# A change to a kernel

A Trainium2 kernel in raw Bass. Each change is traced through the code before it is run; then its result is given, and at the end why.

## The inputs

From the reference program:

~~~python
D_MODEL = 1024
BATCH = 1
SEQ = 256
DEPTH = 2
CHUNK = 64
N_MIXERS = 2
N_SSD_LAYERS = (DEPTH + 1) // 2
N_ATTN_LAYERS = DEPTH // 2
EPS = 1e-6
SSD_EXPAND = 2
SSD_D_INNER = SSD_EXPAND * D_MODEL
SSD_HEAD_DIM = 64
SSD_HEADS = SSD_D_INNER // SSD_HEAD_DIM
SSD_GROUPS = 4
SSD_HEADS_PER_GROUP = SSD_HEADS // SSD_GROUPS
SSD_STATE = 128
SSD_CONV = 4
SSD_CONV_CH = SSD_D_INNER + 2 * SSD_GROUPS * SSD_STATE
SSD_IN = SSD_D_INNER + SSD_CONV_CH + SSD_HEADS
ATTN_HEADS = 8
ATTN_HEAD_DIM = D_MODEL // ATTN_HEADS // 2
ATTN_V_DIM = 2 * ATTN_HEAD_DIM
ATTN_IN = 3 * D_MODEL
ROPE_THETA = 500000.0
ROPE_DIM = ATTN_HEAD_DIM // 4
Q_BLOCK = 128
D_FF = 2816
FFN_CONV = 3
N_A = DEPTH // 2
N_B = DEPTH - N_A
MEM_LEN = 256
MEM_HEADS = 4
MEM_HEAD_DIM = D_MODEL // 8
MEM_WIDTH = MEM_HEADS * MEM_HEAD_DIM
CONV_DIM = D_MODEL
CONV_WIDTH = 3
FOX_HEADS = 8
FOX_HEAD_DIM = D_MODEL // FOX_HEADS
FOX_WIDTH = FOX_HEADS * FOX_HEAD_DIM
D_FF_2 = ((8 * D_MODEL // 3 + 255) // 256) * 256
def setup_inputs(seed=0):
    out = dict(first_inputs(seed))
    for name, value in second_inputs(seed + 1).items():
        if name != "x":
            out[name + "_2"] = value
    return out
def setup_inputs(seed=0):
    import zlib
    import numpy as np
    out = dict(_drawn_inputs(seed))
    spreads = {}
    factors = {'ssd_conv_b': 2.775,
     'attn_q_norm_g': 2.885,
     'attn_k_norm_g': 2.957,
     'attn_lk1': 3.189,
     'attn_lk2': 5.004,
     'attn_subln_g': 3.048,
     'ffn_conv_b': 3.653,
     'ffn_norm_2': 4.304,
     'mix_norm_2': 2.909,
     'mem_norm_2': 8.0,
     'kv_norm_2': 8.0,
     'final_norm_2': 2.731}
    for name, (base, spread) in spreads.items():
        noise = np.random.default_rng([zlib.crc32(name.encode()), seed]).standard_normal(out[name].shape)
        drawn = base * np.exp(spread * noise) if base else spread * noise
        out[name] = __import__('jax').numpy.asarray(drawn.astype(out[name].dtype))
    for name, factor in factors.items():
        out[name] = (out[name] * factor).astype(out[name].dtype)
    return out
~~~

## The kernel

This version passes the check below. Parts that the changes do not touch are left out, as marked.

~~~python
import math
from contextlib import ExitStack, contextmanager
import numpy as np
import concourse.bass as bass
from concourse import mybir
F32 = mybir.dt.float32
F32R = mybir.dt.float32r
I32 = mybir.dt.int32
ACT = mybir.ActivationFunctionType
ALU = mybir.AluOpType
AX_X = mybir.AxisListType.X
P = 128
T = 256
TH = T // P
# ... lines 15 to 20 left out
GATE_PARTS = (6, 7, 7, 7, 5)
OUT_TILES = (5, 5, 6)
# ... lines 23 to 26 left out
ROW_RING = 4
KV_PARTS = (4, 3) * 8
# ... lines 29 to 32 left out
JOINT_UPS = (3, 3, 2, 2, 2, 2, 2, 2, 2, 2, 2)
# ... lines 34 to 36 left out
JOINT_KEYS = {1: (0, 1), 4: (2, 3)}
SSD_INNER, SSD_GROUPS, SSD_STATE, SSD_HEADS, SSD_HD, SSD_TAPS = 2048, 4, 128, 32, 64, 4
# ... lines 39 to 44 stand in the diff
FT = FF // P
FU = FT // 2
# ... lines 47 to 49 left out
MEM_HEADS, FOX_HEADS = 4, 8
MASKED = -3.0e38
# ... lines 52 to 57 stand in the diff
    def value(self, ahead=0):
        v = (self.n + ahead) * self.step
        return v if self.loop is None else v + self.loop * (self.per * self.step)
    def plus(self):
        self.n += 1
        return self.step
    def next(self, n=1):
        self.n += n
        return self.value()
# ... lines 67 to 71 left out
        self.eng, self.sem, self.all = eng, sem, {}
# ... lines 73 to 142 left out
def build_program(nc, A, out):
    with ExitStack() as ctx:
# ... lines 145 to 159 left out
        proj = sb("proj", [P, 40, T])
# ... lines 161 to 167 left out
        ident = sb("ident", [P, P])
# ... lines 169 to 182 left out
        S = sb("scratch", [P, 7168])
        def scr(at, *shape):
            n = int(np.prod(shape))
            assert at + n <= 7168
            v = S[:, at:at + n]
            if len(shape) == 1:
                return v
            names = "abc"[:len(shape)]
            return v.rearrange("p (" + " ".join(names) + ") -> p " + " ".join(names),
                               **{names[i]: shape[i] for i in range(1, len(shape))})
        ps = ctx.enter_context(nc.psum_tensor("ps", [P, 8, 512], F32))
        STAT, FFN_STAT = 7, 3
        mem_squares, mem_partial = proj[:, 24:32, :], proj[:, 32, :]
        squares = scr(0, DK, T)
        partial = scr(2048, T)
        f_in = scr(2304, 2, 2, T)
        f_out = scr(3328, 2, 2, T)
        hidden = scr(4352, 2, T)
        conv_in, conv_out = proj[:, 8:10, :], proj[:, 10:12, :]
        last_conv_out = proj[:, 12:14, :]
        ssd_sp = [proj[:, 12:14, :].rearrange("p k t -> p (k t)")[:, 64 * i:64 * i + 64].rearrange("p (a n) -> p a n", a=TH)
                  for i in range(8)]
        ssd_small_sum, ssd_rows = proj[:, 14, :], proj[:, 15, :]
# ... lines 206 to 223 stand in the diff
        sp = [scr(5632 + 64 * i, TH, 32) for i in range(8)]
        v_tok = scr(0, TH, 1024)
        s_buf = [scr(2048 + 512 * i, 2, T) for i in range(2)]
        p_buf = [scr(3072 + 512 * i, 2, T) for i in range(2)]
        probs = [scr(4096 + 256 * i, T) for i in range(2)]
        probs_t = [scr(4608 + 256 * i, T) for i in range(2)]
        tiny = [scr(5120 + 16 * i, 8, 2) for i in range(2)]
        neg_cum = scr(5376, T)
        key_rows = [mem_k[:, 0, :, :], mem_v[:, 0, :, :].rearrange("p a n -> p (a n)").rearrange("p (h t) -> p h t", t=T)]
        first_rows = scr(5632, FOX_HEADS, P)
        qk_sq = [scr(2304 + 512 * i, 2, T) for i in range(3)]
        qk_rn = [scr(3840 + 512 * i, 2, T) for i in range(3)]
        second_q = [scr(5632 + 512 * i, 2, T) for i in range(3)] + [proj[:, 38:40, :]]
# ... lines 237 to 245 left out
        def rows(ap, n):
            return ap.unsqueeze(1).broadcast_to([P, n, ap.shape[-1]])
        def each(ap, n):
            return ap.unsqueeze(2).broadcast_to([P, ap.shape[-1], n])
        def flat(ap):
            return ap.rearrange("p k t -> p (k t)")
        def bank(b, n=2):
            return ps[:, b, :].rearrange("p (k t) -> p k t", k=n)
# ... lines 254 to 277 left out
        def y_bank(p):
            return 4 if p % 2 else 7
# ... lines 280 to 414 left out
        def _(pool):
# ... lines 416 to 443 left out
            pool.wait_ge(sem("turned"), TURNED_BEFORE_DIFF)
# ... lines 445 to 447 left out
        def _(pe):
            mm = nc.tensor.matmul
            c = Counts(pe, sem)
            bank_free = c("bank_free")
# ... lines 452 to 471 left out
            mask_ready = c("mask_ready")
# ... lines 473 to 493 left out
            small_ready = c("small_ready")
# ... lines 495 to 506 stand in the diff
            y_squares = c("y_squares")
# ... lines 508 to 556 left out
            def down_unit(first=False, last=False, ms=range(DK), begin=True, end=True):
# ... lines 558 to 563 left out
                for m in ms:
                    o = ps[:, m // 2, (m % 2) * T:(m % 2 + 1) * T]
                    for k in range(2):
                        hi, lo = wh[:, k, m * P:(m + 1) * P], wl[:, k, m * P:(m + 1) * P]
                        mm(o, hi, act_hi[:, s, k, :], start=(first and k == 0 and m % 2 == 0), stop=False,
                           skip_group_check=True)
# ... lines 570 to 653 left out
            def turn_tiles(b, blocks):
                for j, t in enumerate(blocks):
                    last = nc.tensor.transpose(ps[:, b, j * P:(j + 1) * P], t, ident[:])
                last.then_inc(turned.sem, turned.plus())
# ... lines 658 to 675 left out
            def turn_b():
                pe.wait_ge(in_ready.sem, in_ready.next(4))
                turn_tiles(0, [proj[:, 32 + g, 0:P] for g in range(SSD_GROUPS)])
                for a in range(TH):
                    for g in range(SSD_GROUPS):
                        tok = slice(a * P, (a + 1) * P)
                        last = mm(ps[:, 1 + a, g * P:(g + 1) * P], proj[:, 32 + g, tok], proj[:, 36 + g, tok],
                                  start=True, stop=True)
                last.then_inc(cb_done.sem, cb_done.plus())
            def decay_sums():
                pe.wait_ge(dA_ready.sem, dA_ready.next())
                mm(ps[:, STAT, 0:64], upper[:], dA, start=True, stop=True)
                mm(ps[:, STAT, 64:96], ones[:], dA[:, 0:32], start=True, stop=True)
                for a in range(TH):
                    last = mm(ps[0:SSD_HEADS, STAT, T + a * P:T + (a + 1) * P], dA[:, 32 * a:32 * a + 32], upper[:],
                              start=True, stop=True)
                last.then_inc(cumsum_done.sem, cumsum_done.plus())
# ... lines 693 to 721 stand in the diff
                        return
# ... lines 723 to 728 stand in the diff
                            pe.wait_ge(evacuated.sem, evacuated.value())
                        m = t % DK
                        down_unit(first=(t < DK), ms=range(m, m + 1), begin=(m == 0), end=(m == DK - 1))
                def square_sum(g):
# ... lines 733 to 735 left out
                    for j in range(4):
                        last = mm(ps[:, 5, 0:T], ones[:], group_squares[g][:, j, :], start=(j == 0), stop=(j == 3))
                    last.then_inc(group_sum.sem, group_sum.plus())
                for t in range(SSD_STEPS):
# ... lines 740 to 744 left out
                    if t % 2 == 0 and g + 1 < SSD_GROUPS:
                        pe.wait_ge(in_ready.sem, in_ready.next(2))
                        turn_x(g + 1, 0, 6)
                        if t == 4:
# ... lines 749 to 759 stand in the diff
                for _ in range(3):
                    down_unit()
# ... lines 762 to 856 left out
            pe.wait_ge(bank_free.sem, bank_free.next())
            turn_x(0, 1, 0)
# ... lines 859 to 867 stand in the diff
            def qk_sum(j):
# ... lines 869 to 871 left out
                mm(ps[:, j % 2, :], half_ones[:], flat(qk_sq[j % 3]), start=True,
                   stop=True).then_inc(qk_summed.sem, qk_summed.plus())
            def turn_value(b, first_bank):
                for a in range(TH):
# ... lines 876 to 879 left out
            turn_input(mem_flat.rearrange("p (a n) -> p a n", a=TH))
            for n in range(2, 12):
                up_unit()
                if n == 2:
                    pe.wait_ge(bank_free.sem, bank_free.next(4))
# ... lines 885 to 898 left out
            def o_sum(i):
                pe.wait_ge(o_squares.sem, o_squares.next())
                mm(ps[:, 6, :], ones[:], flat(o_sq[i]), start=True, stop=True).then_inc(o_summed.sem, o_summed.plus())
            def diff_step(t):
                part = sum(KV_PARTS[:t])
# ... lines 904 to 920 left out
            pe.wait_ge(bank_free.sem, bank_free.next(2))
# ... lines 922 to 955 left out
            def query_parts(t):
                part = sum(JOINT_UPS[:t])
# ... lines 958 to 986 left out
        def _(act):
# ... lines 988 to 1026 left out
            qk_rstd = c("qk_rstd")
            qk_rotated = c("qk_rotated")
# ... lines 1029 to 1038 stand in the diff
            setup_read = c("setup_read")
            z_ready = c("z_ready")
# ... lines 1041 to 1052 left out
            state_ready = c("state_ready")
# ... lines 1054 to 1056 left out
            turned = c("turned")
# ... lines 1058 to 1071 left out
            def split(s):
                act.wait_ge(landed[s].sem, landed[s].next())
                f(w_hi[:, s, :], raw[:, s, :], ACT.Copy).then_inc(hi_split.sem, hi_split.plus())
# ... lines 1075 to 1117 left out
            def inverse_root(dst, src, scale):
                f(dst, src, ACT.Ln, bias=eps_col, scale=scale).then_inc(step.sem, step.plus())
                act.wait_ge(step.sem, step.value())
                return f(dst, dst, ACT.Exp, scale=-0.5)
            def copy_low(w, b):
                f(f_in[:, w, :, :], low_part(b), ACT.Copy).then_inc(low_copied.sem, low_copied.plus())
# ... lines 1124 to 1147 left out
            def feed(src, j, s):
                f(act_hi[:, s, :, :], src[:, 2 * j:2 * j + 2, :],
                  ACT.Copy).then_inc(act_hi_made.sem, act_hi_made.plus())
# ... lines 1151 to 1162 left out
            def ffn(conv=None, ahead=True):
# ... lines 1164 to 1194 left out
                def give(s):
                    act.wait_ge(hidden_ready.sem, hidden_ready.next())
                    f(act_hi[:, s, :, :], hidden, ACT.Copy).then_inc(act_hi_made.sem, act_hi_made.plus())
# ... lines 1198 to 1224 left out
            def softmax_attention(kinds, between=lambda n: None):
# ... lines 1226 to 1242 left out
                def copy_turned(n):
# ... lines 1244 to 1246 left out
                    f(probs_t[n % 2][:, 0:nk], ps[:, turned_bank(kind), 0:nk],
                      ACT.Copy).then_inc(probs_copied.sem, probs_copied.plus())
                def copy_out(n):
                    kind, h, _ = steps[n]
                    act.wait_ge(out_done.sem, out_done.next())
                    f(proj[:, attention(kind)[2] + h, :], ps[:, 7, 0:T], ACT.Copy).then_inc(out_read.sem, out_read.plus())
# ... lines 1253 to 1265 left out
            def copy_values(turned_before, by_token):
                turned.n = turned_before
                for i in range(4):
                    act.wait_ge(turned.sem, turned.next())
                    a, b = (i // 2, i % 2) if by_token else (i % 2, i // 2)
                    f(v_tok[:, a, 512 * b:512 * b + 512], ps[:, 3 + i if by_token else a, :],
                      ACT.Copy).then_inc(values_copied.sem, values_copied.plus())
            def softplus(sp=sp):
# ... lines 1274 to 1277 left out
                f(sp[2], sp[1], ACT.Exp, scale=-1.0).then_inc(sp_exp.sem, sp_exp.plus())
                act.wait_ge(sp_one.sem, sp_one.next())
                f(sp[4], sp[3], ACT.Ln).then_inc(sp_ln.sem, sp_ln.plus())
            def small_weights():
                act.wait_ge(small_landed.sem, small_landed.next())
                f(small_hi[:], small_raw[:], ACT.Copy).then_inc(small_hi_made.sem, small_hi_made.plus())
# ... lines 1284 to 1310 left out
            def take_input(b):
                if b >= 2:
                    act.wait_ge(turned.sem, b + 2)
                    f(x[:, 2 * b:2 * b + 2, :], bank(b), ACT.Copy).then_inc(x_ready.sem, 1)
# ... lines 1315 to 1333 left out
            def load_rows(p):
                act.dma_start(decay_rows[p % ROW_RING],
                              row_store[2 * p:2 * p + 2, :].unsqueeze(0).broadcast_to([P, 2, T])).then_inc(
                    rows_landed[p % ROW_RING].sem, rows_landed[p % ROW_RING].plus())
            def exps(p):
                act.wait_ge(seg_ready.sem, seg_ready.next())
                for q in range(2):
                    for a in range(TH):
# ... lines 1342 to 1355 stand in the diff
            for i, (kind, j) in enumerate(SSD_ORDER):
                if kind == "xbc":
# ... lines 1358 to 1360 left out
                if i == 6:
                    softplus(ssd_sp)
# ... lines 1363 to 1369 stand in the diff
                elif i == 10:
# ... lines 1371 to 1377 stand in the diff
                    state_copy(0, 1)
# ... lines 1379 to 1383 left out
            def group_root(g):
                rs = group_rs[g % 3]
                act.wait_ge(group_sum.sem, group_sum.next())
                f(rs, ps[:, 5, 0:T], ACT.Ln, bias=eps_col,
                  scale=1.0 / (SSD_INNER // SSD_GROUPS)).then_inc(step.sem, step.plus())
                act.wait_ge(step.sem, step.value())
# ... lines 1390 to 1395 stand in the diff
            def feed_out(i):
                act.wait_ge(source_ready.sem, source_ready.next())
# ... lines 1398 to 1417 stand in the diff
                    for j in GATE_ACTIVE[t]:
# ... lines 1419 to 1421 left out
            for j in range(1, 7):
# ... lines 1423 to 1426 left out
                if j < 5:
                    feed_out(j + 3)
# ... lines 1429 to 1433 left out
            def qk_root(j):
# ... lines 1435 to 1438 left out
                f(qk_rn[j % 3], qk_rn[j % 3], ACT.Exp, scale=-0.5).then_inc(qk_rstd.sem, qk_rstd.plus())
            def part_queries(j):
                act.wait_ge(qk_rotated.sem, qk_rotated.next())
                q = proj[:, 2 * j:2 * j + 2, :]
                f(second_q[j], q, ACT.Copy, scale=halves[:, 1:2]).then_inc(step.sem, step.plus())
                act.wait_ge(step.sem, step.value())
                f(q, q, ACT.Copy, scale=halves[:, 0:1]).then_inc(q_parted.sem, q_parted.plus())
            for n in range(11):
                one_unit(late=skip)
                if n == 2:
                    act.wait_ge(trig_in.sem, trig_in.next())
                    f(sin[:], scr(5632, T), ACT.Sin).then_inc(step.sem, step.plus())
                    f(cos[:], scr(5632, T), ACT.Sin, scale=0.5).then_inc(half_sin.sem, half_sin.plus())
                    logs_and_exps()
                    act.wait_ge(lam_in.sem, lam_in.next(2))
                    f(cols[:, 4:6], cols[:, 6:8], ACT.Exp).then_inc(lam_exp.sem, lam_exp.plus())
# ... lines 1455 to 1475 left out
            def o_root(i):
                act.wait_ge(o_summed.sem, o_summed.next())
                inverse_root(flat(o_rs[i]), ps[:, 6, :], 1.0 / P).then_inc(o_rstd.sem, o_rstd.plus())
# ... lines 1479 to 1526 left out
            f(small_hi[:, :, 0:FOX_HEADS], small_raw[:, :, 0:FOX_HEADS],
              ACT.Copy).then_inc(small_hi_made.sem, small_hi_made.plus())
# ... lines 1529 to 1567 left out
            inverse_root(cols[:, 8:10], ps[:, STAT, 0:TH], 1.0 / D).then_inc(rstd_ready.sem, rstd_ready.plus())
# ... lines 1569 to 1573 left out
        def _(dve):
            v = nc.vector
            tt, stt, ts = v.tensor_tensor, v.scalar_tensor_tensor, v.tensor_scalar
# ... lines 1577 to 1581 left out
            bank_free = c("bank_free")
# ... lines 1583 to 1619 left out
            mask_ready = c("mask_ready")
# ... lines 1621 to 1624 left out
            probs_ready = c("probs_ready")
            qk_normed = c("qk_normed")
# ... lines 1627 to 1635 stand in the diff
            setup_read = c("setup_read")
            shifted = c("shifted")
# ... lines 1638 to 1649 left out
            step = c("vec_step")
            su_done = c("su_done")
# ... lines 1652 to 1658 stand in the diff
            y_read = c("y_read")
            slot, unit = [0], [0]
            def f32(ap):
                return ap.bitcast(F32)
            def split_part(part):
                s, half = slot[0], slice(1024 * part, 1024 * part + 1024)
                if part == 0:
                    dve.wait_ge(hi_split.sem, hi_split.next())
                ins = tt(w_lo[:, s, half], raw[:, s, half], f32(w_hi[:, s, half]), ALU.subtract)
                if part:
# ... lines 1669 to 1671 left out
            def split(s):
                dve.wait_ge(hi_split.sem, hi_split.next())
                tt(w_lo[:, s, :], raw[:, s, :], f32(w_hi[:, s, :]),
                   ALU.subtract).then_inc(lo_split.sem, lo_split.plus())
# ... lines 1676 to 1705 left out
            def evacuate(dst, s):
                tt(dst, bank(4 + s), rows(rstd[:], 2), ALU.mult).then_inc(evacuated.sem, evacuated.plus())
# ... lines 1708 to 1710 left out
            def evacuate_narrow(w, b):
                tt(f_in[:, w, :, :], bank(b), rows(rstd[:], 2), ALU.mult).then_inc(evacuated.sem, evacuated.plus())
# ... lines 1713 to 1725 left out
            def residual(scale=1.0):
                def take(b):
                    dve.wait_ge(bank_summed.sem, bank_summed.next())
                    t = x[:, 2 * b:2 * b + 2, :]
                    stt(t, bank(b), scale, t, ALU.mult, ALU.add).then_inc(x_ready.sem, x_ready.plus())
# ... lines 1731 to 1737 left out
            def norm(gain, g0, take=None, stats=True, renew=True, src=x, sq=squares, total=partial,
                     ahead=False, wide=True):
                for b in range(5):
                    if take and b < 4:
                        take(b)
                    for k in (2 * b - 2, 2 * b - 1):
                        if gain and k >= 0:
                            dve.wait_ge(h_hi_made.sem, h_hi_made.next())
                            stt(h_lo[:, k, :], src[:, k, :], vcol(gain, g0 + k), f32(h_hi[:, k, :]),
                                ALU.mult, ALU.subtract).then_inc(h_ready.sem, h_ready.plus())
# ... lines 1748 to 1763 left out
            def feed(src, j, s):
                dve.wait_ge(act_hi_made.sem, act_hi_made.next())
                tt(act_lo[:, s, :, :], src[:, 2 * j:2 * j + 2, :], f32(act_hi[:, s, :, :]),
                   ALU.subtract).then_inc(hid_ready.sem, hid_ready.plus())
# ... lines 1768 to 1783 left out
            def ffn(conv=None, ahead=True):
# ... lines 1785 to 1826 left out
                def give(s):
                    dve.wait_ge(act_hi_made.sem, act_hi_made.next())
                    tt(act_lo[:, s, :, :], hidden, f32(act_hi[:, s, :, :]),
                       ALU.subtract).then_inc(hid_ready.sem, hid_ready.plus())
# ... lines 1831 to 1859 left out
            def copy_values(dst, b0):
                for i, d in enumerate(dst):
                    dve.wait_ge(turned.sem, turned.next())
                    v.tensor_copy(d, ps[:, b0 + i, :]).then_inc(bank_free.sem, bank_free.plus())
# ... lines 1864 to 1867 left out
            def softplus(negate, bias, n, b=STAT, sp=sp):
                dve.wait_ge(small_turned.sem, small_turned.next())
                o = ps[:, b, T:T + 64].rearrange("p (a n) -> p a n", a=TH)[:, :, 0:n]
                tt(sp[0][:, :, 0:n], o, rows(bias, TH), ALU.add).then_inc(step.sem, step.plus())
# ... lines 1872 to 1875 left out
                ts(sp[3], sp[2], 1.0, None, ALU.add).then_inc(sp_one.sem, sp_one.plus())
                dve.wait_ge(sp_one.sem, sp_one.value())
                ts(sp[5], sp[3], -1.0, None, ALU.add).then_inc(step.sem, step.plus())
                dve.wait_ge(step.sem, step.value())
                ts(sp[6], sp[5], 0.0, None, ALU.is_equal).then_inc(step.sem, step.plus())
# ... lines 1881 to 1893 left out
                ts(sp[7], sp[0], 0.0, None, ALU.max).then_inc(step.sem, step.plus())
# ... lines 1895 to 1897 left out
            def small_weights(n):
                dve.wait_ge(small_hi_made.sem, small_hi_made.next())
                tt(small_lo[:, :, 0:n], small_raw[:, :, 0:n], f32(small_hi[:, :, 0:n]),
                                         ALU.subtract).then_inc(small_ready.sem, small_ready.plus())
            def softmax_attention(kinds, between=lambda n: None):
# ... lines 1903 to 1925 left out
                def normalise(n):
# ... lines 1927 to 1940 left out
                    ts(o, p[:, 0, 0:nk], t[:, 3, 0:1], None, ALU.mult).then_inc(step.sem, step.plus())
# ... lines 1942 to 1952 left out
            def first_low(k):
                dve.wait_ge(h_hi_made.sem, h_hi_made.next())
                stt(h_lo[:, k, :], x[:, k, :], vcol("norm_mix_g", k), f32(h_hi[:, k, :]),
                    ALU.mult, ALU.subtract).then_inc(h_ready.sem, h_ready.plus())
# ... lines 1957 to 1959 left out
            for b in range(2):
                dve.wait_ge(turned.sem, turned.next())
                v.tensor_copy(x[:, 2 * b:2 * b + 2, :], bank(b)).then_inc(x_ready.sem, x_ready.plus())
            x_ready.n += 2
            dve.wait_ge(turned.sem, turned.next())
# ... lines 1965 to 1982 left out
            dve.wait_ge(turned.sem, turned.next())
# ... lines 1984 to 2008 left out
            def head_decays():
                dve.wait_ge(extras.sem, extras.next(EARLY_EXTRAS))
                d_skip = heads[:, 2, :].rearrange("p (t q) -> p t q", q=2)
                for q in range(2):
# ... lines 2013 to 2018 stand in the diff
                dve.wait_ge(decay_rate.sem, decay_rate.next())
                stt(dA.rearrange("p (a n) -> p a n", a=TH), ssd_sp[7], -1.0, rows(heads[:, 1, :], TH),
                    ALU.mult, ALU.mult).then_inc(dA_ready.sem, dA_ready.plus())
            def decay_columns():
                dve.wait_ge(cumsum_done.sem, cumsum_done.next())
                v.tensor_copy(a_cs, ps[:, STAT, 0:64]).then_inc(step.sem, step.plus())
                v.tensor_copy(ssd_rows[0:SSD_HEADS, :],
# ... lines 2026 to 2032 stand in the diff
                dve.wait_ge(cb_done.sem, cb_done.next())
# ... lines 2034 to 2049 stand in the diff
                if y_old.due():
                    dve.wait_ge(y_old.sem, y_old.value())
                for q in range(2):
                    ins = tt(seg[p % 4][:, q, :].rearrange("p (a t) -> p a t", a=TH),
                             decay_rows[p % ROW_RING][:, q, :].rearrange("p (a t) -> p a t", a=TH),
                             each(pair_acs[:, p, q, :], P), ALU.min)
                ins.then_inc(seg_ready.sem, seg_ready.plus())
            def mask(p):
# ... lines 2058 to 2067 stand in the diff
                    mask(p)
            for i, (kind, j) in enumerate(SSD_ORDER):
# ... lines 2070 to 2075 left out
                elif i == len(SSD_ORDER) - 2:
# ... lines 2077 to 2081 left out
                elif i == 6:
                    head_decays()
                elif i == 7:
                    take_b()
                elif i == 9:
                    decay_columns()
                elif i == 10:
                    dve.wait_ge(decay_done.sem, decay_done.next())
# ... lines 2090 to 2098 stand in the diff
                    for p in range(2):
# ... lines 2100 to 2105 stand in the diff
                dve.wait_ge(y_done.sem, y_done.next())
                t = proj[:, 16 + p, :]
                stt(t, t, heads[:, 3, p:p + 1], ps[:, y_bank(p), 0:T], ALU.mult,
# ... lines 2109 to 2115 left out
            def norm_tiles(i):
                if i % 2 == 0:
                    dve.wait_ge(group_rstd.sem, group_rstd.next())
                for t in (2 * i, 2 * i + 1):
                    ins = stt(proj[:, 16 + t, :], proj[:, 16 + t, :], vcol("ssd_norm_g", t), group_rs[i // 2 % 3],
                              ALU.mult, ALU.mult)
                ins.then_inc(source_ready.sem, source_ready.plus())
            gated_y, out_slot = proj[:, 16:32, :], 20 % RING
            def feed_out(i):
                feed(gated_y, i, (out_slot + i) % RING)
            for t in range(SSD_STEPS):
                g = t // 2
                for p in (2 * t, 2 * t + 1):
                    take_y(p)
                if 0 < t < SSD_STEPS - 1:
# ... lines 2131 to 2141 stand in the diff
                if t == 0:
# ... lines 2143 to 2156 stand in the diff
                    tt(proj[:, 8 + 2 * i:10 + 2 * i, :], bank(i), rows(rstd[:], 2),
                       ALU.mult).then_inc(evacuated.sem, evacuated.plus())
                if t in SSD_SPLIT:
                    split_next()
            for j in range(7):
                dve.wait_ge(su_done.sem, su_done.next())
# ... lines 2163 to 2169 stand in the diff
                    norm_tiles(7)
                if 0 < j < 5:
                    feed_out(j + 3)
# ... lines 2173 to 2176 left out
            for b in range(4):
                dve.wait_ge(turned.sem, turned.next())
                v.tensor_copy(mem_raw[:, 2 * b:2 * b + 2, :], bank(b)).then_inc(bank_free.sem, bank_free.plus())
# ... lines 2180 to 2182 left out
            v.tensor_copy(ang, scr(6400, T).bitcast(I32)).then_inc(step.sem, step.plus())
            dve.wait_ge(step.sem, step.value())
            ts(ang, ang, freq_col, None, ALU.mult).then_inc(step.sem, step.plus())
            dve.wait_ge(step.sem, step.value())
            ts(turns, ang, 1.0 / (2 * math.pi), ROUND, ALU.mult, ALU.add).then_inc(step.sem, step.plus())
            dve.wait_ge(step.sem, step.value())
            ts(turns, turns, -ROUND, None, ALU.add).then_inc(step.sem, step.plus())
# ... lines 2190 to 2194 left out
            ts(ang, ang, 3.1415925, -3.1415925, ALU.min, ALU.max).then_inc(trig_in.sem, trig_in.plus())
# ... lines 2196 to 2204 left out
            def finish_tables():
# ... lines 2206 to 2208 left out
                ts(cos[:], cos[:], -2.0, 1.0, ALU.mult, ALU.add).then_inc(step.sem, step.plus())
                dve.wait_ge(lam_exp.sem, lam_exp.next())
                tt(lam_col, cols[:, 5:6], cols[:, 4:5], ALU.subtract).then_inc(step.sem, step.plus())
                dve.wait_ge(step.sem, step.value())
                ts(lam_col, lam_col, -LAMBDA_INIT, None, ALU.add).then_inc(step.sem, step.plus())
                ts(subln_col, vcol("attn_subln_g", 0), 1.0 - LAMBDA_INIT, None, ALU.mult).then_inc(step.sem, step.plus())
# ... lines 2215 to 2219 left out
            def rotate_pair(j, parts=range(3)):
                t = proj[:, 2 * j:2 * j + 2, :]
                if 0 in parts:
# ... lines 2223 to 2225 left out
                    tt(qk_a, t, rows(cos[:], 2), ALU.mult).then_inc(step.sem, step.plus())
                if 1 in parts:
                    dve.wait_ge(qk_swapped[j % 2].sem, qk_swapped[j % 2].next(4))
                    tt(qk_b, qk_swap[j % 2], rows(sin[:], 2), ALU.mult).then_inc(step.sem, step.plus())
# ... lines 2230 to 2243 left out
            for k in range(DK):
                dve.wait_ge(h_hi_made.sem, h_hi_made.next())
                stt(h_lo[:, k, :], mem_raw[:, k, :], vcol("mem_norm_2", k), f32(h_hi[:, k, :]),
                    ALU.mult, ALU.subtract).then_inc(h_ready.sem, h_ready.plus())
            split_next()
            def to_memory(j, s):
                l, i = j // 4, j % 4
                tt(mem_k[:, l, 2 * i:2 * i + 2, :] if i < 2
                   else proj[:, 32 + 4 * l + 2 * i - 4:32 + 4 * l + 2 * i - 2, :], bank(5 - j % 2),
                   rows(rstd[:], 2), ALU.mult).then_inc(evacuated.sem, evacuated.plus())
# ... lines 2254 to 2272 left out
            def copy_memory(j):
                if j != 1:
                    for a in range(TH):
                        dve.wait_ge(turned.sem, turned.next())
                        v.tensor_copy(mem_v[:, j // 2, a, :], ps[:, 4 + a, :]).then_inc(bank_free.sem, bank_free.plus())
# ... lines 2278 to 2322 left out
            ts(log_f, sp[7][:, :, 0:FOX_HEADS], -1.0, None, ALU.mult).then_inc(log_f_ready.sem, log_f_ready.plus())
            ffn(ahead=False)
            dve.wait_ge(cum_f_done.sem, cum_f_done.next())
            v.tensor_copy(cum_f, ps[:, STAT, T:T + 16].rearrange("p (a h) -> p a h",
                                                                 a=TH)).then_inc(step.sem, step.plus())
# ... lines 2328 to 2376 left out
            dve.wait_ge(turned.sem, turned.next(4))
# ... lines 2378 to 2387 left out
    for name, value in inputs.items():
# ... lines 2389 to 2396 left out
~~~

## The check

Each version is built for the chip and then run in the instruction-level simulator with its race detector on. The run must end, and the outputs must be finite and agree with the reference within bounds. A version can fail by a data race, a semaphore race, a deadlock, NaN or inf, wrong values, a read of memory that it has not written, or a refusal by the build. The simulator fills memory that was never written with NaN and refuses most reads of bytes that still belong to an earlier tile. The race detector takes semaphore waits and drains, with what follows from them, as order. Queue order serves between TensorE's matmuls and transposes, except in the row-tile case below; on another engine it does not order a compute instruction's write after an earlier compute instruction's read, whatever the distance. It also counts as data races, when nothing orders them, two engines on one PSUM bank and 32-partition quadrant, reads included; two matmuls from different row tiles of one tiling mode into one bank and quadrant; and two Pool instructions in which different Q7 cores both read or both write the same 16 partitions, the cores being counted from each operand's start partition. A wait on an engine's compute instruction covers its earlier compute instructions. Most reads of SBUF or PSUM bytes last written under another tensor's name are refused, padding included.

## Change 1, to the kernel above

~~~diff
--- before.py
+++ after.py
@@ -39,6 +39,7 @@
 SSD_PAIRS = SSD_HEADS // 2
 SSD_STEPS = SSD_PAIRS // 2
 LATE_XBC = (6, 7)
+TURNED_BEFORE_X = 4 + 2 + 1
 TURNED_BEFORE_DIFF = 4 + 2 + 1 + TH * SSD_GROUPS + 4
 SSD_XBC = SSD_INNER + 2 * SSD_GROUPS * SSD_STATE
 FF = 2816
@@ -52,6 +53,7 @@
 TWO_PI_HI = 6.28125
 TWO_PI_LO = 2 * math.pi - 6.28125
 ROUND = 1.5 * 2.0 ** 23
+SMALLEST_STEP = 1.0e-30
 class Tally:
     def __init__(self, sem, start, step):
         self.sem, self.n, self.step, self.loop, self.per = sem, start, step, None, 0
@@ -206,18 +208,18 @@
         freq_row = scr(7040, P)[0:1, :]
         mem_flat = mem_v[:].rearrange("p l a n -> p (l a n)")
         mem_raw = mem_k[:].rearrange("p l h t -> p (l h) t")
-        x_dt = [[scr(1024 * g + 512 * a, 8, 64) for a in range(TH)] for g in range(2)]
+        x_tok = [[scr(1024 * g + 512 * a, 8, 64) for a in range(TH)] for g in range(2)]
         state = [scr(2048 + 512 * g, 512) for g in range(2)]
         cb = scr(3072, 4, TH, P)
         b_tok = scr(4096, 4, P)
         x_dec = [scr(4608 + 512 * g, 8, 64) for g in range(2)]
         seg = [mem_flat[:, 512 * i:512 * i + 512].rearrange("p (q n) -> p q n", q=2) for i in range(4)]
-        row_e = ([scr(5632 + 256 * i, 2, P) for i in range(3)]
-                 + [proj[:, 32, :].rearrange("p (q t) -> p q t", q=2)])
+        y_off = [scr(5632, 512), proj[:, 32:34, :].rearrange("p k t -> p (k t)")]
         row_flat = mem_k[:].rearrange("p l h t -> p (l h t)")
         decay_rows = [row_flat[:, 512 * i:512 * i + 512].rearrange("p (q t) -> p q t", q=2) for i in range(ROW_RING)]
         neg_acs = scr(6400, 64)
-        group_rs = [scr(6464, T), proj[:, 33, :], proj[:, 34, :]]
+        group_rs = [scr(6464, T), scr(6144, T), proj[:, 34, :]]
+        dt_log, row_decay = scr(6720, 64), scr(7040, 32)
         dt_tok, dA, a_cs = scr(6784, 64), scr(6848, 64), scr(6912, 64)
         dt_dec, dec = scr(6976, 32), scr(7008, 32)
         small_sum = scr(6144, T)
@@ -495,12 +497,15 @@
             staged = c("staged", step=16)
             stat_done = c("stat_done")
             state_done = c("state_done")
+            x_dec_ready = c("x_dec_ready")
+            x_taken = c("x_taken")
+            state_read = c("state_read")
+            y_off_ready = c("y_off_ready")
             state_ready = c("state_ready")
             su_done = c("su_done")
             sums_ready = c("sums_ready")
             turned = c("turned")
             values_copied = c("values_copied")
-            x_dt_ready = c("x_dt_ready")
             x_staged = c("x_staged", step=16)
             y_done = c("y_done")
             y_read = c("y_read", -2)
@@ -693,29 +698,38 @@
             def turn_x(g, a, b):
                 turn_tiles(b, [proj[:, 16 + 4 * g + j, a * P:(a + 1) * P] for j in range(4)])
             def new_state(g, b):
-                pe.wait_ge(x_dt_ready.sem, x_dt_ready.next())
+                pe.wait_ge(x_taken.sem, x_taken.next(2))
+                pe.wait_ge(x_dec_ready.sem, x_dec_ready.next())
                 mm(ps[:, b, :], b_tok[:, g, :], flat(x_dec[g % 2]), start=True,
                    stop=True).then_inc(state_done.sem, state_done.plus())
+            def state_out(g, b):
+                pe.wait_ge(state_ready.sem, state_ready.next())
+                mm(ps[:, b, :], proj[:, 36 + g, P:T], state[g % 2], start=True,
+                   stop=True).then_inc(state_read.sem, state_read.plus())
             def ssd_pairs():
                 def heads_out(p):
                     g = p // 4
                     pe.wait_ge(mask_ready.sem, mask_ready.next())
                     if p % 4 == 0:
-                        pe.wait_ge(state_ready.sem, state_ready.next())
+                        pe.wait_ge(y_off_ready.sem, y_off_ready.next())
                     if y_read.due():
                         pe.wait_ge(y_read.sem, y_read.value())
+                    mm(ps[:, y_bank(p), P:T], y_off[g % 2][:, p % 4 * P:p % 4 * P + P], ident[:],
+                       start=True, stop=False, skip_group_check=True)
                     for q in range(2):
                         h, m = (2 * p + q) % 8, seg[p % 4][:, q, :]
                         o = ps[64 * q:64 * q + 64, y_bank(p), :]
-                        mm(o[:, 0:P], x_dt[g % 2][0][:, h, :], m[:, 0:P], start=True, stop=True)
-                        mm(o[:, P:T], x_dt[g % 2][1][:, h, :], m[:, P:T], start=True, stop=False)
-                        last = mm(o[:, P:T], state[g % 2][:, 64 * h:64 * h + 64], row_e[p % 4][:, q, :],
-                                  start=False, stop=True)
+                        mm(o[:, P:T], x_tok[g % 2][1][:, h, :], m[:, P:T], start=False, stop=True,
+                           skip_group_check=True)
+                        last = mm(o[:, 0:P], x_tok[g % 2][0][:, h, :], m[:, 0:P], start=False, stop=True,
+                                  skip_group_check=True)
                     last.then_inc(y_done.sem, y_done.plus())
-                def parts(t):
+                def parts(t, halfway=lambda: None):
                     if t < len(GATE_PARTS):
                         part = sum(GATE_PARTS[:t])
                         for k in range(part, part + GATE_PARTS[t]):
+                            if k == part + GATE_PARTS[t] // 2:
+                                halfway()
                             if k == 3 * DK:
                                 pe.wait_ge(evacuated.sem, evacuated.value(-3))
                             up_unit(ks=range(k % DK, k % DK + 1), b=k // DK, reused=False)
@@ -723,6 +737,8 @@
                     i = t - len(GATE_PARTS)
                     tile = sum(OUT_TILES[:i])
                     for t in range(tile, tile + OUT_TILES[i]):
+                        if t == tile + OUT_TILES[i] // 2:
+                            halfway()
                         if t == 0:
                             pe.wait_ge(evacuated.sem, evacuated.value(-1))
                         elif t == 6:
@@ -749,11 +765,13 @@
                             pe.wait_ge(group_rstd.sem, group_rstd.value(1))
                         turn_x(g + 1, 1, 5)
                     elif t % 2 and g + 1 < SSD_GROUPS:
-                        pe.wait_ge(bank_free.sem, bank_free.next())
                         new_state(g + 1, 6)
                     if t % 2 and t >= 3:
                         square_sum(g - 1)
-                    parts(t)
+                    if t % 2 and g + 1 < SSD_GROUPS:
+                        parts(t, lambda: state_out(g + 1, 6))
+                    else:
+                        parts(t)
                 down_unit()
                 down_unit()
                 square_sum(3)
@@ -859,9 +877,9 @@
             more_ups(2)
             up_unit(ks=range(DK // 2))
             pe.wait_ge(cb_read.sem, cb_read.next())
-            pe.wait_ge(bank_free.sem, bank_free.next())
             new_state(0, 1)
             up_unit(ks=range(DK // 2, DK))
+            state_out(0, 1)
             up_unit(b=3, reused=False)
             ssd_pairs()
             conv_ffn()
@@ -1029,10 +1047,12 @@
             q_parted = c("q_parted")
             qk_squares = c("qk_squares")
             qk_summed = c("qk_summed")
-            row_exp = c("row_exp")
             rows_copied = c("rows_copied")
             rows_stored = c("rows_stored", step=16)
             rows_landed = [c(f"rows_landed{i}", step=16) for i in range(ROW_RING)]
+            x_taken = c("x_taken")
+            dt_floored = c("dt_floored")
+            dt_logs = c("dt_logs")
             rstd_ready = c("rstd_ready")
             scored = c("scored")
             seg_ready = c("seg_ready")
@@ -1342,14 +1362,15 @@
                         col, m = 32 * a + 2 * p + q, seg[p % 4][:, q, a * P:(a + 1) * P]
                         last = f(m, m, ACT.Exp, bias=neg_acs[:, col:col + 1])
                 last.then_inc(decay_ready.sem, decay_ready.plus())
-                f(row_e[p % 4], decay_rows[p % ROW_RING][:, :, P:T], ACT.Exp).then_inc(row_exp.sem, row_exp.plus())
             def two_exps(t):
                 for p in (2 * t, 2 * t + 1):
                     exps(p)
                 if 2 * t + ROW_RING < SSD_PAIRS:
-                    act.wait_ge(row_exp.sem, row_exp.value())
                     for p in (2 * t, 2 * t + 1):
                         load_rows(p + ROW_RING)
+            def take_x(g, a, b):
+                act.wait_ge(turned.sem, TURNED_BEFORE_X + 2 * g + a + 1)
+                f(flat(x_tok[g % 2][a]), ps[:, b, :], ACT.Copy).then_inc(x_taken.sem, x_taken.plus())
             def state_copy(g, b):
                 act.wait_ge(state_done.sem, state_done.next())
                 f(state[g % 2], ps[:, b, :], ACT.Copy).then_inc(state_ready.sem, state_ready.plus())
@@ -1363,7 +1384,10 @@
                     f(heads[:, 1, :], heads[:, 1, :], ACT.Exp).then_inc(decay_rate.sem, decay_rate.plus())
                 elif i == 9:
                     logs_and_exps()
+                    act.wait_ge(dt_floored.sem, dt_floored.next())
+                    f(dt_log, dt_log, ACT.Ln).then_inc(dt_logs.sem, dt_logs.plus())
                     act.wait_ge(decay_in.sem, decay_in.next())
+                    f(row_decay, a_cs[:, 32:64], ACT.Exp)
                     f(dec, dec, ACT.Exp).then_inc(decay_done.sem, decay_done.plus())
                     act.wait_ge(rows_copied.sem, rows_copied.next())
                     act.dma_start(row_store, ssd_rows[0:SSD_HEADS, :]).then_inc(rows_stored.sem, rows_stored.plus())
@@ -1371,7 +1395,10 @@
                     act.wait_ge(rows_stored.sem, rows_stored.value())
                     for p in range(ROW_RING):
                         load_rows(p)
+                elif i == 11:
+                    take_x(0, 0, 3)
                 elif i == 12:
+                    take_x(0, 1, 0)
                     logs_and_exps()
                     two_exps(0)
                 elif i == 13:
@@ -1390,6 +1417,8 @@
                 f(rs, rs, ACT.Exp, scale=-0.5).then_inc(group_rstd.sem, group_rstd.plus())
             for j in LATE_XBC:
                 silu_xbc(j, None)
+            take_x(1, 0, 6)
+            take_x(1, 1, 5)
             silu_z(3, None)
             logs_and_exps()
             gated_y, out_slot = proj[:, 16:32, :], 20 % RING
@@ -1398,20 +1427,22 @@
                 feed(gated_y, i, (out_slot + i) % RING)
             for t in range(SSD_STEPS):
                 g = t // 2
-                if t % 2 and g + 1 < SSD_GROUPS:
-                    state_copy(g + 1, 6)
+                if t >= 4:
+                    feed_out(t - 4)
                 if t % 2 and t >= 3:
                     group_root(g - 1)
+                if t == 0:
+                    state_copy(1, 6)
                 if t + 2 < SSD_STEPS:
                     two_exps(t + 2)
-                if t in (4, 6):
-                    feed_out(t // 2 - 2)
+                if t in (2, 4):
+                    state_copy(g + 1, 6)
+                if t in (1, 3):
+                    take_x(g + 2, 0, 6)
+                    take_x(g + 2, 1, 5)
                 if t in SSD_RENEWED:
                     act.wait_ge(su_done.sem, su_done.next())
                     split_next()
-                if t == 7:
-                    feed_out(2)
-                    feed_out(3)
                 if t % 2:
                     group_square(g)
                 if t in GATE_ACTIVE:
@@ -1627,9 +1658,13 @@
             qk_rotated = c("qk_rotated")
             qk_rstd = c("qk_rstd")
             qk_swapped = [c(f"qk_swapped{i}", step=16) for i in range(2)]
-            row_exp = c("row_exp")
             rows_copied = c("rows_copied")
             rows_landed = [c(f"rows_landed{i}", step=16) for i in range(ROW_RING)]
+            x_dec_ready = c("x_dec_ready")
+            state_read = c("state_read")
+            y_off_ready = c("y_off_ready")
+            dt_floored = c("dt_floored")
+            dt_logs = c("dt_logs")
             rstd_ready = c("rstd_ready")
             scored = c("scored")
             seg_ready = c("seg_ready")
@@ -1652,7 +1687,6 @@
             sums_ready = c("sums_ready")
             trig_in = c("trig_in")
             turned = c("turned")
-            x_dt_ready = c("x_dt_ready")
             x_ready = c("x_ready")
             y_done = c("y_done")
             y_old = c("y_done", -4)
@@ -2013,6 +2047,8 @@
                     rng = slice(64 * q, 64 * q + 64)
                     v.tensor_copy(heads[rng, 3, 0:16], d_skip[rng, :, q]).then_inc(step.sem, step.plus())
                 softplus(False, heads[:, 0, :], SSD_HEADS, sp=ssd_sp)
+                ts(dt_log.rearrange("p (a n) -> p a n", a=TH), ssd_sp[7], SMALLEST_STEP, None,
+                   ALU.max).then_inc(dt_floored.sem, dt_floored.plus())
                 v.tensor_copy(dt_tok.rearrange("p (a n) -> p a n", a=TH),
                               ssd_sp[7]).then_inc(small_free.sem, small_free.plus())
                 dve.wait_ge(small_free.sem, small_free.value())
@@ -2026,7 +2062,8 @@
                               ps[0:SSD_HEADS, STAT, T:2 * T]).then_inc(rows_copied.sem, rows_copied.plus())
                 dve.wait_ge(step.sem, step.value())
                 tt(dec, ps[:, STAT, 64:96], a_cs[:, 0:32], ALU.subtract).then_inc(decay_in.sem, decay_in.plus())
-                ts(neg_acs, a_cs, -1.0, None, ALU.mult).then_inc(step.sem, step.plus())
+                dve.wait_ge(dt_logs.sem, dt_logs.next())
+                tt(neg_acs, dt_log, a_cs, ALU.subtract).then_inc(step.sem, step.plus())
             def take_b():
                 dve.wait_ge(turned.sem, turned.next())
                 v.tensor_copy(flat(b_tok), ps[:, 0, :]).then_inc(bank_free.sem, bank_free.plus())
@@ -2034,16 +2071,15 @@
                 for a in range(TH):
                     ins = tt(cb[:, :, a, :], bank(1 + a, 4), rows(upper[:], 4), ALU.mult)
                 ins.then_inc(cb_read.sem, cb_read.plus())
-            def x_first(g, b):
-                hs = slice(8 * g, 8 * g + 8)
+            def decay_x(g, b):
                 dve.wait_ge(turned.sem, turned.next())
-                b0 = bank(b, 8)
-                tt(x_dt[g % 2][0], b0, each(dt_tok[:, hs], 64), ALU.mult).then_inc(step.sem, step.plus())
-                tt(x_dec[g % 2], b0, each(dt_dec[:, hs], 64), ALU.mult).then_inc(bank_free.sem, bank_free.plus())
-            def x_second(g, b):
-                dve.wait_ge(turned.sem, turned.next())
-                tt(x_dt[g % 2][1], bank(b, 8),
-                   each(dt_tok[:, 32 + 8 * g:40 + 8 * g], 64), ALU.mult).then_inc(x_dt_ready.sem, x_dt_ready.plus())
+                tt(x_dec[g % 2], bank(b, 8), each(dt_dec[:, 8 * g:8 * g + 8], 64),
+                   ALU.mult).then_inc(x_dec_ready.sem, x_dec_ready.plus())
+                turned.n += 1
+            def decay_y_off(g, b):
+                dve.wait_ge(state_read.sem, state_read.next())
+                tt(y_off[g % 2].rearrange("p (h n) -> p h n", h=8), bank(b, 8),
+                   each(row_decay[:, 8 * g:8 * g + 8], 64), ALU.mult).then_inc(y_off_ready.sem, y_off_ready.plus())
             pair_acs = a_cs.rearrange("p (a n q) -> p n q a", a=TH, q=2)
             def segments(p):
                 dve.wait_ge(rows_landed[p % ROW_RING].sem, rows_landed[p % ROW_RING].next())
@@ -2058,10 +2094,7 @@
                 g = p // 4
                 dve.wait_ge(decay_ready.sem, decay_ready.next())
                 m = seg[p % 4]
-                tt(m, m, rows(flat(cb[:, g, :, :]), 2), ALU.mult).then_inc(step.sem, step.plus())
-                dve.wait_ge(row_exp.sem, row_exp.next())
-                tt(row_e[p % 4], row_e[p % 4], rows(proj[:, 36 + g, P:T], 2),
-                   ALU.mult).then_inc(mask_ready.sem, mask_ready.plus())
+                tt(m, m, rows(flat(cb[:, g, :, :]), 2), ALU.mult).then_inc(mask_ready.sem, mask_ready.plus())
             def split_and_masks():
                 split_next()
                 for p in range(2, 4):
@@ -2090,9 +2123,8 @@
                     tt(dt_dec, dt_tok[:, 0:32], dec, ALU.mult).then_inc(step.sem, step.plus())
                     dve.wait_ge(step.sem, step.value())
                 elif i == 11:
-                    x_first(0, 3)
+                    decay_x(0, 3)
                 elif i == 12:
-                    x_second(0, 0)
                     for p in range(2):
                         segments(p)
                 elif i == 13:
@@ -2100,6 +2132,7 @@
                         mask(p)
                     for p in range(2, 4):
                         segments(p)
+                    decay_y_off(0, 1)
             def take_y(p):
                 if p % 4 == 0:
                     dve.wait_ge(in_ready.sem, in_ready.next(2 if p else 6))
@@ -2131,11 +2164,9 @@
                     for p in (2 * t + 2, 2 * t + 3):
                         mask(p)
                 if t % 2 == 0 and g + 1 < SSD_GROUPS:
-                    x_first(g + 1, 6)
-                    x_second(g + 1, 5)
-                if t == 6:
-                    norm_tiles(1)
-                    feed_out(1)
+                    decay_x(g + 1, 6)
+                if t >= 4:
+                    feed_out(t - 4)
                 if t + 2 < SSD_STEPS:
                     for p in (2 * t + 4, 2 * t + 5):
                         segments(p)
@@ -2143,14 +2174,10 @@
                     split_next()
                 for p in (2 * t, 2 * t + 1):
                     gate(p)
-                if t == 4:
-                    norm_tiles(0)
-                    feed_out(0)
-                elif t == 7:
-                    norm_tiles(2)
-                    norm_tiles(3)
-                    feed_out(2)
-                    feed_out(3)
+                if t % 2 and g + 1 < SSD_GROUPS:
+                    decay_y_off(g + 1, 6)
+                if t >= 3:
+                    norm_tiles(t - 3)
                 if t in GATE_READ:
                     i = GATE_READ[t]
                     dve.wait_ge(su_done.sem, su_done.next())
@@ -2163,7 +2190,6 @@
                 if j < 6:
                     split_next()
                 if j == 0:
-                    norm_tiles(4)
                     norm_tiles(5)
                 elif j == 3:
                     norm_tiles(6)
~~~

### Trace

**1. Hunks in order.**
- Constants: `TURNED_BEFORE_X` = 7 and `SMALLEST_STEP`.
- Buffers: `x_dt` becomes `x_tok` (same bytes). `row_e` goes. `y_off` is scratch 5632..6143 and `proj[32:34]`. `group_rs[1]` moves to 6144..6399. `dt_log` is 6720..6783 and `row_decay` is 7040..7071.
- PE counters: `x_dec_ready`, `x_taken`, `state_read` and `y_off_ready` are added, `x_dt_ready` removed.
- PE: `new_state` waits on the new pair. `state_out` is new. `heads_out` starts from `y_off` through `ident`. `parts` gains `halfway`. Two `bank_free` waits go.
- ACT: `take_x` reads banks 3, 0, 6 and 5. Ln of `dt_log` and Exp into `row_decay` are added. The loop order changes, with `feed_out(t - 4)`.
- DVE: floored `dt_log`, new `neg_acs`, `decay_x` and `decay_y_off`; `mask` shrinks; `norm_tiles(t - 3)`.

**2. Does the algebra hold?** `neg_acs` is now ln(dt) − a_cs, so the Exp in `exps` yields decay times dt, and unscaled `x_tok` suffices. Masked entries give exp(ln dt), which is finite, and the floor 1e-30 keeps Ln finite. `state_out` gives [token, head·64]; `row_decay` multiplies per token and head, taken from `a_cs[:, 32:64]`, the second token tile. The product with `ident` transposes 128 columns into two heads of a pair. The values agree with the old form.

**3. Do the accumulation bits in the y bank work?** For p = 0 the first matmul writes bank 7, columns 128..255, with `start=True`. By the Trainium skill's PSUM page that clears the bits of the whole bank over the written quadrants, here all four. The `o[:, P:T]` matmuls then add, while the `o[:, 0:P]` matmuls find clear bits and overwrite. q = 0 touches quadrants 0 and 1, q = 1 quadrants 2 and 3. The sums are right.

**4. Are the small operands ordered?** DVE writes `dt_log` and increments `dt_floored`. ACT waits for it, takes Ln and increments `dt_logs`; DVE waits for that before `tt(neg_acs, dt_log, a_cs, ...)`. ACT reads `a_cs` for `row_decay` after `decay_in`, which follows the `a_cs` copy on DVE. DVE reads `row_decay` after the `decay_done` wait at i = 10. These closures are explicit. `freq_row` shares 7040 onwards; its load and use are left out, so nothing is concluded there.

**5. Do the `turned` numbers match?** `take_x(0, 0, 3)` waits for 8 and `take_x(0, 1, 0)` for 9. Before them come 4 + 2 + 1 turns. Group 1 gives 10 and 11, group 3 gives 14 and 15, and 15 + 4 = 19 is `TURNED_BEFORE_DIFF`. On DVE, `decay_x` takes 8 and `turned.n += 1` skips 9. The counts agree, and only PE increments `turned`.

**6. Do two engines meet in the bank of the first token tile?** Earlier, DVE alone read it. Now there are two readers:

DVE: `dve.wait_ge(turned.sem, turned.next())`, then `tt(x_dec[g % 2], bank(b, 8), ...)`.

ACT: `act.wait_ge(turned.sem, TURNED_BEFORE_X + 2 * g + a + 1)`, then `f(flat(x_tok[g % 2][a]), ps[:, b, :], ACT.Copy)`.

For group 0 both read bank 3, all 128 partitions, after `turned` reaches 8. For groups 1 to 3 both read bank 6. The bytes are only read, but the PSUM page says that ScalarE and VectorE reads in one bank and quadrant collide, reads against reads included, and the check counts such a pair as a race. An order between them is therefore needed.

**7. Does another wait supply that order?** Take group 2. ACT at t = 1 runs `two_exps(3)`, then `take_x(2, 0, 6)` behind `turned` 12. The seg waits of `two_exps(3)` concern `segments(6)` and `segments(7)`, which DVE issues at t = 1, before its `decay_x(2, 6)` of t = 2. They cannot make ACT wait for that later read.

In the other direction, DVE at t = 2 does `take_y(4)`, `take_y(5)`, `mask(6)`, `mask(7)` and `decay_x(2, 6)`. The masks wait on `decay_ready` from exps 6 and 7, which ACT issues before `take_x(2, 0, 6)`. The `y_done` waits concern pairs 4 and 5, whose matmuls use group 0 and 1 data. Nothing printed there follows ACT's copy of bank 6.

The increments made by the two reads are `x_taken` and `x_dec_ready`. Both are waited on by PE, in `new_state`: `pe.wait_ge(x_taken.sem, x_taken.next(2))` and the `x_dec_ready` line. That protects the later overwrite of bank 6, not one reader from the other. The added ACT counters hold no `x_dec_ready`, and the added DVE counters no `x_taken`. `new_state` comes after both reads, so no path back through PE can order them.

Group 1 has the same shape: `take_x(1, 0, 6)` before ACT's loop, `decay_x(1, 6)` at DVE's t = 0, both behind `turned` 10. Group 0 has lines left out around the i = 11 bodies, but the group 2 pair stands on printed waits. The reads are unordered.

**8. Could a slot reuse fail earlier?** `take_x(2, ...)` overwrites `x_tok[0]` after a PE turn issued behind group 0's heads, and MATMULs complete in program order by the TensorE page. `decay_y_off(2, 6)` overwrites `y_off[0]` after `state_read` of group 2, behind group 0's heads too. `y_off[1]` covers B tiles 32 and 33, last used in `turn_b`, earlier on PE than `state_out(1, 6)`. `group_rs[0]` is rewritten for group 3 after ACT's `feed_out(1)` has waited for `norm_tiles(1)`.

**9. Is there a cycle?** ACT at t = 0 waits in `state_copy(1, 6)` for PE's `new_state` of t = 1. That needs masks 2 and 3, whose exps precede ACT's loop, `x_taken` 4, also before it, and `x_dec_ready` from DVE t = 0. `state_out(1, 6)` then needs that copy, and DVE at t = 1 waits for `state_read`. At t = 3, `group_root(0)` precedes `take_x(3, ...)`, so PE's `group_rstd` wait at t = 4 can be met. `feed_out(0)` at t = 4 follows `norm_tiles(0)` of t = 3. The removed `bank_free` increments and waits are four each. No cycle appears in the printed lines; the split ring's depth is left out.

**10. Weighing.** Arithmetic, counts and buffer reuse hold where printed. The fault is the unordered pair of ACT and DVE reads of one PSUM bank, once per group, bank 3 and then bank 6. It does not depend on data, and for group 2 no printed wait can order it. The forecast is a data race reported as a PSUM bank conflict between `take_x` and `decay_x`.

Verdict before the run: it fails with a data race (chance of passing: 5 in 100).

### Result

The version failed with a data race.

~~~text
PsumBankConflict: PSUM bank conflict (core 0): Activation READ(ps) and the earlier DVE READ(ps) both use PSUM bank 3, partitions 0-31, and nothing orders them: the earlier instruction is DVE instruction #131 and engine Activation is only synchronized with DVE instructions through #130.
Prior Instruction I-13188 : DVE TensorTensor wait:S[turned]>=8 out=[dt.float32@scratch_set+4608:[[7168, 128], [1, 512]]] in=[dt.float32@ps_set+1536:[[4096, 128], [1, 512]], dt.float32@scratch_set+6976:[[7168, 128], [1, 8], [0, 64]]] op=AluOpType.mult  update:S[x_dec_ready]++1
Current Instruction I-10918 : ACT Activation wait:S[turned]>=8 out=[dt.float32@scratch_set:[[7168, 128], [1, 512]]] in=[dt.float32@ps_set+1536:[[4096, 128], [1, 512]], 0, 1, 0] func=ActivationFunctionType.Copy  update:S[x_taken]++1
~~~

## Trying a fix

Steps 6 and 7 found this fault. DVE #131, `decay_x(0, 3)`, and ACT's `take_x(0, 0, 3)` both read bank 3 after `turned` 8, and ACT is synchronized only through #130. Making DVE wait for `x_taken` at `2 * g + 1` orders all four groups; the opposite wait would hold ACT's splits of t = 1 behind DVE's t = 2.

~~~diff
--- before.py
+++ after.py
@@ -1664,4 +1664,5 @@
             state_read = c("state_read")
             y_off_ready = c("y_off_ready")
+            x_taken = c("x_taken")
             dt_floored = c("dt_floored")
             dt_logs = c("dt_logs")
@@ -2074,4 +2075,5 @@
             def decay_x(g, b):
                 dve.wait_ge(turned.sem, turned.next())
+                dve.wait_ge(x_taken.sem, 2 * g + 1)
                 tt(x_dec[g % 2], bank(b, 8), each(dt_dec[:, 8 * g:8 * g + 8], 64),
                    ALU.mult).then_inc(x_dec_ready.sem, x_dec_ready.plus())
~~~

Each first-tile copy is ACT's increment 1, 3, 5 or 7 of `x_taken`, so DVE now reads that bank after it. The second-tile increment follows the counted ones on ACT, so no semaphore race. ACT issues the copies of groups 2 and 3 one step before DVE needs them, and no cycle shows. The remaining risk is a second fault hidden behind the first: `freq_row` sharing columns with `row_decay`, or the left-out split ring stalling behind `state_copy`. Chance of passing: 71 in 100.

The patched version passed the check.

The patched version passed, so the wait closed the conflict and neither risk of the forecast stopped the run; it was not run on a chip. The patch cures the fault: each first-tile read on DVE now follows ACT's copy, and both reads stay. It gives up only their overlap. That the opposite wait would hold back "ACT's splits of t = 1" rests on `SSD_RENEWED`, whose values are left out, and no run tested it.

## Why change 1 failed

The deciding rule is the PSUM page's, and the check states it too: two engines in one bank and 32-partition quadrant conflict, read against read included. In the kernel before the change DVE alone read the first token tile from its bank, in `x_first`, on one queue.

A run on a chip could go wrong too: the page measured such paired reads raising `PSUM_COLLISION` and mostly returning wrong data. This kernel was not run on a chip.

The trace in hindsight. The forecast of the trace was right: step 6 found the pair and step 7 decided it.

Step 7 says of pairs 4 and 5 "whose matmuls use group 0 and 1 data". With `g = p // 4` both are group 1 only; the finding does not change. Steps 7 and 10 also go too far in saying that the group 2 pair is unordered on the printed waits. DVE ends a step with `if t in SSD_SPLIT:` and `split_next()`, and its splits wait for `hi_split`, which ACT may increment at t = 1 after `take_x(2, 0, 6)`. The values of `SSD_SPLIT` and `SSD_RENEWED` are left out, so group 2 stays open; the message shows the conflict for group 0.

Step 7 left group 0 open because of unprinted lines around i = 11; the message settles that no wait there orders the pair. Step 4 left `freq_row` open and step 9 the split ring; step 8 relied on the unprinted calls of `heads_out` for its order behind group 0's heads. The failure does not settle the split ring or the order behind group 0's heads. The patched version leaves those parts alone and passed, so the check found no fault in them.

To carry over. When a change gives a PSUM bank a second reader on another engine in the same 32-partition quadrant, check for an order between the two readers themselves, by a wait or by a chain of waits that leads from one to the other; a shared producer wait and a later consumer that waits for both do not order them.
